# A change to a kernel

A Trainium2 kernel in Tile for eight cores. Each change is traced through the code before it is run; then its result is given, and at the end why.

## The inputs

From the reference program:

~~~python
D_MODEL = 1024
BATCH = 1
SEQ = 128
DEPTH = 2
DEC_BATCH = 1
DEC_SEQ = 512
PAST_LEN = 128
GRID_W = 64
POOL_WINDOWS = (2, 4, 8, 16)
POOL_WIDTH = D_MODEL // 4
POOL_GROUP = POOL_WIDTH // len(POOL_WINDOWS)
HEAD_DIM = 64
N_HEADS = (D_MODEL // 2) // HEAD_DIM
N_KV_HEADS = 2
GQA_GROUP = N_HEADS // N_KV_HEADS
ATTN_WIDTH = N_HEADS * HEAD_DIM
KV_WIDTH = N_KV_HEADS * HEAD_DIM
WINDOW = 128
BLOCK = 128
ROPE_THETA = 10000.0
HY_WIDTH = D_MODEL - POOL_WIDTH - ATTN_WIDTH
HY_ORDER = 2
HY_EMB_DIM = 33
HY_FILTER_HIDDEN = 64
HY_MOD_SHIFT = 0.05
D_FF = 2816
IN_WIDTH = POOL_WIDTH + ATTN_WIDTH + 2 * KV_WIDTH + (HY_ORDER + 1) * HY_WIDTH
N_MOD = 9
NORM_EPS = 1e-6
NEG_INF = -1e30
kernel_name = "hybrid_pool_swa_hyena_diffusion_step"
F32 = jnp.float32
~~~

The reference program's inputs, by name, type and shape, before any split over the cores:

~~~text
x_prompt: bfloat16 [1, 128, 1024]
x_sample: bfloat16 [1, 512, 1024]
cache_k: bfloat16 [1, 2, 128, 2, 64]
cache_v: bfloat16 [1, 2, 128, 2, 64]
c: bfloat16 [1, 1024]
c_ctx: bfloat16 [1024]
ada_w: bfloat16 [2, 1024, 9216]
ada_b: bfloat16 [2, 9216]
norm_w: bfloat16 [2, 3, 1024]
ffn_wg: bfloat16 [2, 2, 1024, 2816]
ffn_wu: bfloat16 [2, 2, 1024, 2816]
ffn_wd: bfloat16 [2, 2, 2816, 1024]
w_in: bfloat16 [2, 1024, 1792]
w_out: bfloat16 [2, 1024, 1024]
pool_w: bfloat16 [2, 4, 64, 64]
pool_scale: bfloat16 [2, 256]
q_norm: bfloat16 [2, 64]
k_norm: bfloat16 [2, 64]
attn_sink: bfloat16 [2, 8]
hy_short_w: bfloat16 [2, 3, 768]
hy_short_b: bfloat16 [2, 768]
hy_f_w1: bfloat16 [2, 33, 64]
hy_f_b1: bfloat16 [2, 64]
hy_f_w2: bfloat16 [2, 64, 64]
hy_f_b2: bfloat16 [2, 64]
hy_f_w3: bfloat16 [2, 64, 1024]
hy_f_b3: bfloat16 [2, 1024]
hy_sin_freq: bfloat16 [2, 2, 64]
hy_decay: bfloat16 [2, 2, 256]
hy_bias: bfloat16 [2, 2, 256]
~~~

## The kernel

This version passes the check below. Parts that the changes do not touch are left out, as marked.

~~~python
import math
import numpy as np
import ml_dtypes
import concourse.bass as bass
import concourse.tile as tile
from concourse import mybir
BF = mybir.dt.bfloat16
HF = mybir.dt.float16
F32 = mybir.dt.float32
I32 = mybir.dt.int32
ALU = mybir.AluOpType
ACT = mybir.ActivationFunctionType
AX = mybir.AxisListType
ALL = ("core_a", "core_b", "hbm")
GROUPS = [list(range(8))]
bf16 = ml_dtypes.bfloat16
EPS = 1e-6
RMAGIC = float(0x5F3759DF)
def input_shard_spec():
    return {
        "c": (None, ALL),
        "c_ctx": (ALL,),
        "ada_w": (None, ALL, None),
        "ffn_wg": (None, None, None, ALL),
        "ffn_wu": (None, None, None, ALL),
        "ffn_wd": (None, None, ALL, None),
    }
def _rsqrt_poly():
    v = np.exp(np.linspace(0, np.log(4.0), 20001)).astype(np.float32)
    i = v.view(np.int32).astype(np.float64)
    y0 = np.rint(i * -0.5 + RMAGIC).astype(np.int32).view(np.float32).astype(np.float64)
    e = v * y0 * y0
    lo, hi = e.min(), e.max()
    k = 400
    x = 0.5 * (lo + hi) + 0.5 * (hi - lo) * np.cos(np.pi * (np.arange(k) + 0.5) / k)
    c2, c1, c0 = np.polyfit(x, x ** -0.5, 2, w=x ** 0.5)
    return float(c0), float(c1), float(c2)
def _tables():
    T = {}
    T["ident"] = np.eye(128).astype(bf16)
    T["ones"] = np.full((128, 128), 1.0 / 1024).astype(bf16)
    T["epsr"] = np.full((1, 256), 1.0).astype(bf16)
# ... lines 43 to 51 left out
    sin = np.zeros((512, 64))
    for h, pos in enumerate((t // 64, t % 64)):
        ang = pos[:, None] * inv[None, :]
        cos[:, h * 32:h * 32 + 16] = np.cos(ang)
# ... lines 56 to 61 left out
    for g, win in enumerate((2, 4, 8, 16)):
        for L in (512, 128):
            P = np.zeros((L, L))
# ... lines 65 to 77 left out
    for L, nm in ((512, "dft"), (128, "dftp")):
        n = 2 * L
        ang = 2 * np.pi * ((np.arange(L)[:, None] * np.arange(L)[None, :]) % n) / n
        C = np.cos(ang)
        S = np.sin(ang)
        S[:, 0] = (-1.0) ** np.arange(L)
        full = np.stack([C, S, S.T]).reshape(3, L // 128, 128, L).transpose(2, 0, 1, 3).reshape(128, -1)
        T[nm] = full.astype(bf16)
    z = []
    tr = []
# ... lines 88 to 102 left out
MANUAL = {mybir.EngineType.PE, mybir.EngineType.DVE, mybir.EngineType.Activation, mybir.EngineType.Pool}
class Stream:
    def __init__(self, name, cond, chunk, idx):
        self.name, self.cond, self.chunk, self.idx = name, cond, chunk, idx
        self.prio = 0
def kernel(tc, ins, outs):
    nc = tc.nc
    V, S, PE, SY, GP = nc.vector, nc.scalar, nc.tensor, nc.sync, nc.gpsimd
    c0, c1, c2 = _rsqrt_poly()
    sc2 = math.sqrt(c2)
    T = {k: nc.inline_tensor(v, name="tab_" + k) for k, v in _tables().items()}
# ... lines 114 to 118 left out
    with ExitStack() as es:
        cst = es.enter_context(tc.sbuf_pool(name="cst", bufs=1))
        wk = es.enter_context(tc.sbuf_pool(name="wk", bufs=2))
        ps = es.enter_context(tc.psum_pool(name="ps", bufs=2))
        def mx(shape, dt=F32, name="mx"):
            return ps.tile(shape, dt, name=name, tag="mx", bufs=4)
        def load(shape, dt, name, src, eng=None, tag=None, bufs=1, pool=None, **kw):
            t_ = (pool or cst).tile(shape, dt, name=name, tag=tag or name, bufs=bufs)
            (eng or SY).dma_start(out=t_[:] if "o" not in kw else kw["o"](t_), in_=src)
            return t_
        flip = [0]
        def evac(out, in_, scale=None, bias=None):
            flip[0] ^= 1
            if flip[0]:
                if scale is None and bias is None:
                    S.copy(out, in_)
                else:
                    S.activation(out, in_, ACT.Identity, scale=1.0 if scale is None else scale, bias=0.0 if bias is None else bias)
            else:
                if scale is None and bias is None:
                    V.tensor_copy(out, in_)
                elif bias is None:
                    V.tensor_scalar(out, in_, scale, None, ALU.mult)
                else:
                    V.tensor_scalar(out, in_, scale, bias, ALU.mult, ALU.add)
        def rsqrt(v_ap, p, n, nm, premul=1.0):
            y = wk.tile([128, n], F32, name="rs_y" + nm)
            a = wk.tile([128, n], F32, name="rs_a" + nm)
            e = wk.tile([128, n], F32, name="rs_e" + nm)
            r = wk.tile([128, n], F32, name="rs_r" + nm)
            V.tensor_scalar(y[:p].bitcast(I32), v_ap.bitcast(I32), -0.5, RMAGIC, ALU.mult, ALU.add)
            V.scalar_tensor_tensor(a[:p], y[:p], sc2, v_ap, ALU.mult, ALU.mult)
            V.tensor_tensor(e[:p], a[:p], y[:p], ALU.mult)
            V.scalar_tensor_tensor(a[:p], e[:p], c1 / sc2, e[:p], ALU.add, ALU.mult)
            V.scalar_tensor_tensor(r[:p], a[:p], c0, y[:p], ALU.add, ALU.mult)
            return r
        def coll(out, in_, stream, rearrange=None, repeat=None):
            with tc.collective(replica_groups=GROUPS, shared_outs=[out], sems=1, stream=stream) as cc:
                (recv,) = cc.sems
                inc = cc.remote_dma_broadcast_einops(out, in_, remote_sem=recv, rearrange=rearrange, repeat=repeat)
                cc.wait_inc(recv, inc, acquire=[out])
        cb = cst.tile([128, 2], BF, name="cb")
        S.dma_start(out=cb[:, 0:1], in_=ins["c_ctx"].rearrange("(p o) -> p o", o=1))
        S.dma_start(out=cb[:, 1:2], in_=ins["c"].rearrange("o p -> p o"))
        ident = load([128, 128], BF, "ident", T["ident"][:, :])
        identh = cst.tile([128, 128], HF, name="identh")
        V.tensor_copy(identh[:], ident[:])
        ada = [cst.tile([128, 9216], BF, name="ada0", tag="ada")]
        SY.dma_start(out=ada[0][:, 0:3072], in_=ins["ada_w"][0, :, 0:3072])
        xs = []
        for j in (0, 1):
            xs.append(load([128, 1024], BF, f"xs{j}", ins["x_sample"][0, 128 * j:128 * j + 128, :], pool=wk, tag=f"rcvS{j}"))
        st1 = cst.tile([128, 128], BF, name="st1")
        st2 = cst.tile([128, 128], BF, name="st2")
        V.memset(st1[:], 0.0)
        V.memset(st2[:], 0.0)
        SY.dma_start(out=st1[0:72, :], in_=ins["ada_b"][0].rearrange("(r f) -> r f", f=128))
        SY.dma_start(out=st1[72:120, :], in_=ins["norm_w"].rearrange("l i (r f) -> (l i r) f", f=128))
        wts = {}
        def load_ffn(l, i):
            g_ = load([128, 8, 352], BF, f"wg{l}{i}", ins["ffn_wg"][l, i].rearrange("(k p) f -> p k f", p=128), tag="wg", bufs=2)
            u_ = load([128, 8, 352], BF, f"wu{l}{i}", ins["ffn_wu"][l, i].rearrange("(k p) f -> p k f", p=128), tag="wu", bufs=2)
            d_ = cst.tile([128, 3, 1024], BF, name=f"wd{l}{i}", tag="wd", bufs=2)
            SY.dma_start(out=d_[:, 0:2, :], in_=ins["ffn_wd"][l, i, 0:256, :].rearrange("(k p) f -> p k f", p=128))
            SY.dma_start(out=d_[0:96, 2, :], in_=ins["ffn_wd"][l, i, 256:352, :])
            wts["f", l, i] = (g_, u_, d_)
        for j in (2, 3):
            xs.append(load([128, 1024], BF, f"xs{j}", ins["x_sample"][0, 128 * j:128 * j + 128, :], pool=wk, tag=f"rcvS{j}"))
        xs.append(load([128, 1024], BF, "xp", ins["x_prompt"][0], pool=wk, tag="rcvP"))
        load_ffn(0, 0)
        xo = wk.tile([80, 1024], BF, name="xo", tag="sndP", bufs=1)
        for j in range(4):
            SY.dma_start(out=xo[16 * j:16 * j + 16, :], in_=ins["x_sample"][0, bass.ds(pid * 16 + 128 * j, 16), :])
        SY.dma_start(out=xo[64:80, :], in_=ins["x_prompt"][0, bass.ds(pid * 16, 16), :])
        SY.dma_start(out=ada[0][:, 3072:9216], in_=ins["ada_w"][0, :, 3072:9216])
        ones = load([128, 128], BF, "ones", T["ones"][:, :])
        def load_win(l):
            wq = cst.tile([128, 8, 192], BF, name=f"wq{l}", tag="wq")
            wb = cst.tile([128, 8, 128], BF, name=f"wb{l}", tag="wb")
            wi = ins["w_in"][l].rearrange("(k p) f -> p k f", p=128)
            SY.dma_start(out=wb[:, :, 0:32], in_=wi[:, :, bass.ds(pid * 32, 32)])
            SY.dma_start(out=wb[:, :, 32:64], in_=wi[:, :, bass.ds(pid * 32 + 1536, 32)])
            SY.dma_start(out=wb[:, :, 64:96], in_=wi[:, :, bass.ds(pid * 32 + 1024, 32)])
            SY.dma_start(out=wb[:, :, 96:128], in_=wi[:, :, bass.ds(pid * 32 + 1280, 32)])
            SY.dma_start(out=wq[:, :, 0:64], in_=wi[:, :, bass.ds(pid * 64 + 256, 64)])
            SY.dma_start(out=wq[:, :, 64:128], in_=wi[:, :, bass.ds(kvh * 64 + 768, 64)])
            SY.dma_start(out=wq[:, :, 128:192], in_=wi[:, :, bass.ds(kvh * 64 + 896, 64)])
            wts["in", l] = (wq, wb)
        load_win(0)
        NR = 12
# ... lines 209 to 222 left out
        SY.dma_start(out=st2[0:72, :], in_=ins["ada_b"][1].rearrange("(r f) -> r f", f=128))
        mask = load([128, 256], BF, "mask", T["mask"][:, :])
        rope = load([128, 512], F32, "rope", T["rope"][:, :])
        zt = load([66, 640], BF, "zt", T["zt"][:, :])
        trow = load([128, 640], F32, "trow", T["trow"][0:1, :].partition_broadcast(128).rearrange("p o f -> p (o f)"))
        pair = load([128, 128], F32, "pair", T["pair"][:, :])
        fw1 = cst.tile([66, 2, 64], BF, name="fw1")
        fw2 = cst.tile([128, 2, 64], BF, name="fw2")
        fw3 = cst.tile([64, 2, 128], BF, name="fw3")
# ... lines 232 to 234 left out
        for l in range(2):
            SY.dma_start(out=fw3[:, l].rearrange("h (d c) -> h d c", d=4), in_=ins["hy_f_w3"][l].rearrange("h (d c) -> h d c", d=4)[:, :, bass.ds(pid * 32, 32)])
        dft = load([128, 3, 4, 512], BF, "dft", T["dft"][:, :].rearrange("p (a b c) -> p a b c", a=3, b=4))
        dftp = load([128, 3, 1, 128], BF, "dftp", T["dftp"][:, :].rearrange("p (a b c) -> p a b c", a=3, b=1))
        band = load([128, 704], BF, "band", T["band"][bass.ds(grp, 1), :, :].rearrange("o p f -> p (o f)"))
        qkn = cst.tile([128, 2, 128], BF, name="qkn")
        sinkb = cst.tile([128, 2], BF, name="sinkb")
        kcr = cst.tile([128, 2, 64], BF, name="kcr")
        vcr = cst.tile([128, 2, 64], BF, name="vcr")
        wo = []
        pw = cst.tile([32, 2, 64], BF, name="pw")
        for l in range(2):
# ... lines 247 to 251 left out
            w_ = cst.tile([128, 1024], BF, name=f"wo{l}")
# ... lines 253 to 257 left out
        epsb = cst.tile([1, 128], BF, name="epsb")
        epsr = cst.tile([1, 16], BF, name="epsr")
        V.memset(epsb[:], 1.0)
        V.memset(epsr[:], EPS)
        scb = cst.tile([128, 2], BF, name="scb")
        S.activation(scb[:], cb[:], ACT.Silu)
        col1 = cst.tile([128, 120], F32, name="col1")
        pt = mx([128, 128], BF, name="ptr")
        PE.transpose(pt[:, 0:120], st1[0:120, :], ident[0:120, 0:120])
        V.tensor_copy(col1[:], pt[:, 0:120])
        modv = {}
        SSt, SHt, GGt = {}, {}, {}
        def mod_stage(l, j0, j1, nm, bias_col):
            n = j1 - j0
            yield 0, 0, {"mx": 1}
            mp = mx([128, n * 16], name="modp")
            for j in range(n * 8):
                PE.matmul(mp[:, 2 * j:2 * j + 2], ada[l][:, (j0 * 8 + j) * 128:(j0 * 8 + j + 1) * 128], scb[:], start=True, stop=True)
            ms = cst.tile([128, n * 16], F32, name="ms" + nm)
            yield 0.03 * n * 8, 0
            V.tensor_copy(ms[:], mp[:])
            em.rel()
            mr = wk.tile([128, 8, n * 16], F32, name="mr" + nm, tag="mr", bufs=1)
            coll(mr[:], ms[:], "mod", repeat="R p f -> S p R f")
            yield 0, 4.5
            m1 = cst.tile([128, n * 16], F32, name="m1" + nm)
            V.tensor_reduce(m1[:], mr[:].rearrange("p r f -> p f r"), AX.X, ALU.add)
            mm = cst.tile([128, n, 8, 2], F32, name="mm" + nm)
            V.tensor_tensor(mm[:], m1[:].rearrange("p (a b c) -> p a b c", a=n, b=8),
                            bias_col.rearrange("p (a b) -> p a b", a=n).unsqueeze(3).to_broadcast([128, n, 8, 2]), ALU.add)
            for j in range(j0, j1):
                i, kind = divmod(j, 3)
                src = mm[:, j - j0]
                if kind == 0:
                    SHt[l, i] = src
                elif kind == 1:
                    t_ = cst.tile([128, 8, 2], F32, name=f"ss{l}{i}")
                    V.scalar_tensor_tensor(t_[:], src, 1.0, col1[:, 72 + (l * 3 + i) * 8:72 + (l * 3 + i) * 8 + 8].unsqueeze(2).to_broadcast([128, 8, 2]), ALU.add, ALU.mult)
                    SSt[l, i] = t_
                else:
                    if i != 1:
                        t_ = cst.tile([128, 8, 2], F32, name=f"gg{l}{i}")
                        V.tensor_scalar(t_[:], src, 0.5, None, ALU.mult)
                        GGt[l, i] = t_
                    else:
                        GGt[l, i] = src
                    em.set(("mod", l, i), 0.5)
        class Emitter:
            def __init__(self):
                self.tasks = []
                self.ev = {}
                self.t = 0.0
                self.live = 0
                self.held = {}
            def add(self, gen, prio, need=()):
                self.tasks.append([prio, len(self.tasks), 0.0, tuple(need), gen, 0, None])
            def rel(self, n=1):
                self.live -= n
            def set(self, name, delay=0.0):
                self.ev[name] = self.t + delay
            def run(self):
                while self.tasks:
# ... lines 320 to 339 left out
                    except StopIteration:
                        self.tasks.remove(k)
                        continue
                    cost, delay, o = r if len(r) == 3 else (r[0], r[1], {})
                    self.t += cost
                    k[2] = self.t + delay
                    k[3] = tuple(o.get("need", ()))
                    k[5] = o.get("mx", 0)
                    k[6] = o.get("lock")
                    if "unlock" in o:
                        del self.held[o["unlock"]]
                    if "prio" in o:
                        k[0] = o["prio"]
                    for e in o.get("set", ()):
                        self.ev[e] = k[2]
        em = Emitter()
        def start_stream(s):
            xt = s.xt
            ss = wk.tile([128, 1], F32, name="ss0")
            v = wk.tile([128, 1], F32, name="v0")
            junk = wk.tile([128, 1024], BF, name="junk", tag="hc", bufs=1)
            if s.idx % 2 == 0:
                S.activation(junk[:], xt[:], ACT.Square, accum_out=ss[:])
            else:
                V.scalar_tensor_tensor(junk[:], xt[:], 1.0, xt[:], ALU.mult, ALU.mult, accum_out=ss[:])
            V.tensor_scalar(v[:], ss[:], 1.0 / 1024, EPS, ALU.mult, ALU.add)
            r = rsqrt(v[:], 128, 1, "s")
            xn = wk.tile([128, 1024], BF, name="xn", tag="snd" + s.name, bufs=1)
            V.tensor_scalar(xn[:], xt[:], r[:], None, ALU.mult)
            yield 0, 2.5, {"need": [] if s.idx < 2 else [("mod", 0, 0)], "mx": 0 if s.idx < 2 else 1}
            h = wk.tile([128, 8, 128], HF, name="h" + s.name, bufs=1)
            p_ = ps.tile([128, 8, 128], BF, name="xtp", tag="dn" if s.idx < 2 else "mx", bufs=2 if s.idx < 2 else 4)
            for d in range(8):
                PE.transpose(p_[:, d, :], xn[:, 128 * d:128 * d + 128], ident[:])
            yield 0.6, 0.1, {"need": [("mod", 0, 0)]}
            for d in range(8):
                if d % 2:
                    S.activation(h[:, d, :], p_[:, d, :], ACT.Identity, scale=SSt[0, 0][:, d, s.cond:s.cond + 1], bias=SHt[0, 0][:, d, s.cond:s.cond + 1])
                else:
                    V.tensor_scalar(h[:, d, :], p_[:, d, :], SSt[0, 0][:, d, s.cond:s.cond + 1], SHt[0, 0][:, d, s.cond:s.cond + 1], ALU.mult, ALU.add)
            s.h = lambda d: h[:, d, :]
            if s.idx >= 2:
                em.rel()
            yield 0, 1.0
        def send(s, snd, banks, g):
            for e in range(4):
                S.activation(snd[:, :, e, :], banks[0][:, e, :].rearrange("p (r j) -> p r j", r=8), ACT.Identity, scale=g[:, e, s.cond:s.cond + 1], bias=0.0)
            V.tensor_tensor(snd[:, :, 4:8, :].rearrange("p r d j -> p d r j"), banks[1][:].rearrange("p d (r j) -> p d r j", r=8),
                            g[:, 4:8, s.cond:s.cond + 1].unsqueeze(3).to_broadcast([128, 4, 8, 16]), ALU.mult)
        def ffn(s, l, i):
            wg_, wu_, wd_ = wts["f", l, i // 2]
            hm = wk.tile([128, 3, 128], BF, name="hm")
            sg = wk.tile([128, 3, 128], BF, name="sg")
            for b, w_ in enumerate((wg_, wu_)):
                yield 0, 0, {"lock": "gu"[b]}
                acc = ps.tile([128, 3, 128], F32, name="gu"[b], bufs=1)
# ... lines 396 to 404 left out
                else:
                    V.tensor_tensor(hm[:, 0:2, :], sg[:, 0:2, :], acc[:, 0:2, :], ALU.mult)
                    V.tensor_tensor(hm[0:96, 2, :], sg[0:96, 2, :], acc[0:96, 2, :], ALU.mult)
                yield 0.45, 0.05 if b == 0 else 0.75, {"unlock": "gu"[b], "prio": s.prio - (3, 7)[b], "need": [] if b == 0 else [("mod", l, i)]}
            banks = [ps.tile([128, 4, 128], F32, name="dn", bufs=2) for _ in range(2)]
            for b in range(2):
                for f in range(3):
                    m = 128 if f < 2 else 96
                    for e in range(4):
                        d = 4 * b + e
                        PE.matmul(banks[b][:, e, :], wd_[0:m, f, 128 * d:128 * d + 128], hm[0:m, f, :], start=(f == 0 and e == 0), stop=(f == 2), skip_group_check=True)
            s.snd = wk.tile([128, 8, 8, 16], BF, name="snd" + s.name, bufs=1)
            send(s, s.snd, banks, GGt[l, i])
            em.set(("ffn", s.name, l, i))
            yield 1.35, 0
        def exchange(s, l, i):
            base = s.prio
            rcv = wk.tile([128, 8, 128], BF, name="rcv" + s.name, bufs=1)
            coll(rcv[:], s.snd[:].rearrange("p s d j -> p s (d j)"), "x" + s.name, rearrange="R p S f -> S p R f")
            l2, i2 = (l, i + 1) if i < 2 else (l + 1, 0)
            yield 0, 0.9 + 4.0, {"prio": base - 50}
            t1 = wk.tile([128, 4, 128], BF, name="t1")
            V.tensor_tensor(t1[:], rcv[:, 0:4, :], rcv[:, 4:8, :], ALU.add)
            t2 = wk.tile([128, 2, 128], BF, name="t2")
            V.tensor_tensor(t2[:], t1[:, 0:2, :], t1[:, 2:4, :], ALU.add)
            t3 = wk.tile([128, 128], F32, name="t3")
            V.tensor_tensor(t3[:], t2[:, 0, :], t2[:, 1, :], ALU.add)
            xn = wk.tile([128, 8, 16], F32, name="x" + s.name)
            V.tensor_tensor(xn[:].rearrange("p d j -> p (d j)"), s.x[:].rearrange("p d j -> p (d j)"), t3[:], ALU.add)
            s.x = xn
            if l2 == 2:
                yield 0, 1.6
                return
            sq = wk.tile([128, 8, 16], BF, name="sq")
            S.activation(sq[:], xn[:], ACT.Square)
            yield 0, 2.0, {"need": [("mod", l2, i2)], "mx": 1}
            vps = mx([128, 16], name="vps")
            PE.matmul(vps[:], epsb[:], epsr[:, 0:16], start=True, stop=False)
            for d in range(8):
                PE.matmul(vps[:], ones[:], sq[:, d, :], start=False, stop=(d == 7))
            xm = wk.tile([128, 8, 16], F32, name="xm")
            cd = s.cond
            V.tensor_tensor(xm[:], xn[:], SSt[l2, i2][:, :, cd:cd + 1].to_broadcast([128, 8, 16]), ALU.mult)
            yield 0.25, 0.1
            r = rsqrt(vps[:], 128, 16, "x")
            em.rel()
            xr = wk.tile([128, 8, 16], F32, name="xr")
            V.tensor_tensor(xr[:], xm[:], r[:].unsqueeze(1).to_broadcast([128, 8, 16]), ALU.mult)
            ho = wk.tile([128, 8, 16], HF, name="ho" + s.name, bufs=1)
            V.tensor_tensor(ho[:], xr[:], SHt[l2, i2][:, :, cd:cd + 1].to_broadcast([128, 8, 16]), ALU.add)
            yield 0, 0.6
            hr = wk.tile([128, 8, 8, 16], HF, name="h" + s.name, bufs=1)
            coll(hr[:].rearrange("p r d j -> p r (d j)"), ho[:].rearrange("p d j -> p (d j)"), "x" + s.name, repeat="R p f -> S p R f")
            s.h = lambda d: hr[:, :, d, :]
            s.hr = hr
            yield 0, 1.2 + 4.0, {"prio": base}
        RNG = ((0, 512), (512, 128))
        MAGIC = 12582912.0
        cols = cst.tile([128, 96], F32, name="cols")
        sinkf = cst.tile([128, 2], F32, name="sinkf")
        sink8 = cst.tile([128, 2], F32, name="sink8")
        kcT = cst.tile([64, 2, 128], BF, name="kcT")
        coef = {}
        ropew = {}
        def col(l, r, p0=0, p1=128):
            return cols[p0:p1, 72 + NR * l + r:72 + NR * l + r + 1]
        def prep0():
            yield 0, 0, {"mx": 1}
            pt2 = mx([128, 128], BF, name="ptr2")
            PE.transpose(pt2[:, 0:96], st2[0:96, :], ident[0:96, 0:96])
            V.tensor_copy(cols[:], pt2[:, 0:96])
            V.tensor_copy(sinkf[:], sinkb[:])
            V.tensor_scalar(sink8[:], sinkf[:], 8.0, None, ALU.mult)
            em.rel()
            yield 0.2, 1.0, {"set": ["prep0"]}
        def prep(l):
            cn = wk.tile([128, 4, 2, 64], F32, name="cn", bufs=1)
            sn = wk.tile([128, 4, 2, 64], F32, name="sn", bufs=1)
            w_ = qkn[:, l, :].rearrange("p (t d) -> p t d", t=2)
            for t_ in range(2):
                V.tensor_tensor(cn[:, :, t_, :], rope[:, 0:256].rearrange("p (a d) -> p a d", a=4), w_[:, t_, :].unsqueeze(1).to_broadcast([128, 4, 64]), ALU.mult)
                for h in range(2):
                    for x_ in range(2):
                        o = 32 * h + 16 * x_
                        o2 = 32 * h + 16 * (1 - x_)
                        V.tensor_tensor(sn[:, :, t_, o:o + 16], rope[:, 256:512].rearrange("p (a d) -> p a d", a=4)[:, :, o:o + 16], w_[:, t_, o2:o2 + 16].unsqueeze(1).to_broadcast([128, 4, 16]), ALU.mult)
            ropew[l] = (cn, sn)
            wpl = cst.tile([64, 1024], BF, name=f"wpl{l}", tag="wpl")
            SY.dma_start(out=wpl[:], in_=ins["w_out"][l, bass.ds(grp * 64, 64), :])
            yield 0, 0, {"mx": 2}
            pk = mx([128, 256], BF, name="pk")
            PE.transpose(pk[0:64, 0:128], kcr[:, l, :], ident[:])
            V.tensor_copy(kcT[:, l, :], pk[0:64, 0:128])
            pp_ = mx([128, 64], BF, name="ppw")
            PE.transpose(pp_[0:64, 0:32], pw[:, l, :], ident[0:32, 0:32])
            pwT = wk.tile([64, 32], BF, name="pwT")
            V.tensor_scalar(pwT[:], pp_[0:64, 0:32], col(l, 11, 0, 64), None, ALU.mult)
            em.rel(2)
            yield 0.2, 2.5, {"mx": 2}
            for h in range(2):
                pf = mx([128, 512], name="pf")
                PE.matmul(pf[0:32, :], pwT[:], wpl[:, 512 * h:512 * h + 512], start=True, stop=True)
                evac(wo[l][0:32, 512 * h:512 * h + 512], pf[0:32, :])
            em.rel(2)
            yield 0.6, 0.6, {"set": [("prep", l)]}
        def filters(l):
            nd = wk.tile([128, 1], F32, name="nd")
            V.scalar_tensor_tensor(nd[:], col(l, 1), -1.0, col(l, 1), ALU.mult, ALU.min)
            dk = wk.tile([128, 640], F32, name="dk", bufs=1)
            S.activation(dk[:], trow[:], ACT.Exp, scale=nd[:])
            V.tensor_scalar(dk[:], dk[:], 0.05, None, ALU.add)
            fr = wk.tile([64, 2], F32, name="fr")
            fb = wk.tile([64, 2], F32, name="fb")
            V.tensor_scalar(fr[:], cols[0:64, 72 + NR * l + 5:72 + NR * l + 7], 1.0 / (2 * math.pi), None, ALU.mult)
            V.tensor_tensor(fb[:], fr[:], cols[0:64, 72 + NR * l + 3:72 + NR * l + 5], ALU.mult)
            def sine(p_, q, w, out):
                t_ = wk.tile([64, 512], F32, name="fa", bufs=1)
                V.tensor_scalar(t_[:, 0:w], p_, fr[:, q:q + 1], fb[:, q:q + 1], ALU.mult, ALU.add)
                r_ = wk.tile([64, 512], F32, name="fr_", bufs=1)
                V.tensor_scalar(r_[:, 0:w], t_[:, 0:w], MAGIC, MAGIC, ALU.add, ALU.subtract)
                V.tensor_tensor(t_[:, 0:w], t_[:, 0:w], r_[:, 0:w], ALU.subtract)
                S.activation(out, t_[:, 0:w], ACT.Sin, scale=6.283185)
            kf = wk.tile([128, 640], F32, name="kf", bufs=1)
            asum = wk.tile([128, 2], F32, name="asum")
            for q, (o, w) in enumerate(RNG):
# ... lines 530 to 532 left out
                h1 = wk.tile([64, 512], F32, name="fh1", tag="fr_", bufs=1)
                yield 0.25, 0.1
                sine(p1[0:64, 0:w], 0, w, h1[:, 0:w])
                em.rel()
                hl = wk.tile([128, 512], BF, name="fhl", bufs=1)
                yield 0, 2.0
# ... lines 539 to 544 left out
                h2 = wk.tile([64, 512], BF, name="fh2", bufs=1)
                sine(p2[0:64, 0:w], 1, w, h2[:, 0:w])
                em.rel()
                yield 0, 2.8, {"mx": 1}
                p3 = mx([128, 512], name="fp3")
# ... lines 550 to 553 left out
                V.tensor_reduce(asum[:, q:q + 1], kf[:, o:o + w], AX.X, ALU.add, apply_absolute_value=True)
                em.rel()
                yield 0, 1.2
            yield 0, 0, {"mx": 1}
            pa = mx([128, 2], name="pa")
            PE.matmul(pa[:], pair[:], asum[:], start=True, stop=True)
            rk = wk.tile([128, 2], F32, name="rk")
            yield 0.1, 0.2
            V.tensor_scalar(rk[:], pa[:], 1e-6, None, ALU.add)
            em.rel()
            V.reciprocal(rk[:], rk[:])
            kn = wk.tile([128, 640], BF, name="kn", bufs=1)
            for q, (o, w) in enumerate(RNG):
                V.tensor_scalar(kn[:, o:o + w], kf[:, o:o + w], rk[:, q:q + 1], None, ALU.mult)
                V.tensor_tensor(kn[0:64, o:o + 1], kn[0:64, o:o + 1], col(l, 2, 0, 64), ALU.add)
            yield 0, 1.6, {"mx": 1}
            pT = mx([128, 5, 128], BF, name="pkT")
            for a in range(5):
                PE.transpose(pT[:, a, :], kn[:, 128 * a:128 * a + 128], ident[:])
            kT_ = wk.tile([128, 5, 128], BF, name="kT_", bufs=1)
            yield 0.4, 0.1
            S.copy(kT_[:], pT[:])
            em.rel()
            sm = wk.tile([128, 5, 64], BF, name="fsm", bufs=1)
            df = wk.tile([128, 5, 64], BF, name="fdf", bufs=1)
# ... lines 579 to 582 left out
            for q, (nt, tb, base) in enumerate(((4, dft, 0), (1, dftp, 4))):
# ... lines 584 to 598 left out
                k1 = cst.tile([128, 2, 2 * nt, 32], F32, name=f"k1{l}{q}")
                k2 = cst.tile([128, 2, 2 * nt, 32], F32, name=f"k2{l}{q}")
# ... lines 601 to 611 left out
        def mixer_in(s, l):
# ... lines 613 to 619 left out
            hc = wk.tile([128, 8, 128], HF, name="hc", bufs=1)
# ... lines 621 to 630 left out
            ss = wk.tile([128, 2], F32, name="qss")
            for t_ in range(2):
                jk = wk.tile([128, 64], F32, name="qjk")
                S.activation(jk[:], pq[:, t_, :], ACT.Square, accum_out=ss[:, t_:t_ + 1])
            S.copy(st["v"][:, c, :], pq[:, 2, :])
            rs = wk.tile([128, 2, 64], F32, name="rsn")
            if s.cond == 0:
                V.tensor_tensor(rs[:], pq[:, 0:2, :], qkn[:, l, :].rearrange("p (t d) -> p t d", t=2), ALU.mult)
            else:
                cn, sn = ropew[l]
                rc = wk.tile([128, 2, 64], F32, name="rc")
                r2 = wk.tile([128, 2, 64], F32, name="r2")
# ... lines 643 to 649 left out
            vv = wk.tile([128, 2], F32, name="qvv")
            V.tensor_scalar(vv[:], ss[:], 1.0 / 64, EPS, ALU.mult, ALU.add)
            r = rsqrt(vv[:], 128, 2, "q")
            qb = wk.tile([128, 2, 64], HF, name="qb")
            V.tensor_tensor(qb[:], rs[:], r[:].unsqueeze(2).to_broadcast([128, 2, 64]), ALU.mult)
            if s.cond == 0:
                V.tensor_copy(st["kv"][:, 0:64], qb[:, 1, :])
                V.tensor_copy(st["kv"][:, 64:128], st["v"][:, 0, :])
                kvr = wk.tile([128, 8, 128], BF, name="kvr", bufs=1)
# ... lines 659 to 672 left out
        def attn_block(l, st, cond, j, nblk):
# ... lines 674 to 676 left out
            W = nl + (128 if ctx else 0)
# ... lines 678 to 687 left out
            m = wk.tile([128, 1], F32, name="am")
            V.reduce_max(m[:], sp[:, 0:W], axis=AX.X)
            nb = wk.tile([128, 1], F32, name="anb")
            V.tensor_scalar(nb[:], m[:], sink8[:, l:l + 1], -0.125, ALU.max, ALU.mult)
            pr = wk.tile([128, 512], BF, name="pr")
            sm = wk.tile([128, 1], F32, name="asm")
            S.activation(pr[:, 0:W], sp[:, 0:W], ACT.Exp, bias=nb[:], scale=0.125, accum_out=sm[:])
            es_ = wk.tile([128, 1], F32, name="aes")
# ... lines 696 to 698 left out
            dn = wk.tile([128, 1], F32, name="adn")
            V.tensor_tensor(dn[:], sm[:], es_[:], ALU.add)
            V.reciprocal(dn[:], dn[:])
            pn = wk.tile([128, 512], BF, name="pn_")
            V.tensor_scalar(pn[:, 0:W], pr[:, 0:W], dn[:], None, ALU.mult)
            yield 0, 0.9, {"mx": 1}
            nb_ = W // 128
            pT = mx([128, 4, 128], BF, name="ppT")
            for a in range(nb_):
                PE.transpose(pT[:, a, :], pn[:, 128 * a:128 * a + 128], ident[:])
            yield 0.08 * nb_, 0
            pTs = wk.tile([128, 4, 128], BF, name="pTs")
            evac(pTs[:, 0:nb_, :], pT[:, 0:nb_, :])
            em.rel()
            yield 0, 0.6, {"mx": 1}
            op = mx([128, 128], name="op")
# ... lines 715 to 718 left out
            evac(st["YT"][64:128, 128 * j:128 * j + 128], op[64:128, :])
            em.rel()
            em.set(("att", l, cond, j), 0.5)
        def conv_step(l, st, cond, nt, c):
            lo = max(0, 128 * c - 1)
            hi = 128 * c + 127 if c < nt - 1 else 128 * nt
            up, uc = st["up"], st["uc"]
            ua = wk.tile([128, 130], F32, name="ua")
            w = hi - lo
            V.tensor_scalar(ua[:, 0:w], up[:, 1 + lo:1 + hi], col(l, 8), col(l, 10), ALU.mult, ALU.add)
            V.scalar_tensor_tensor(ua[:, 0:w], up[:, lo:hi], col(l, 7), ua[:, 0:w], ALU.mult, ALU.add)
            V.scalar_tensor_tensor(uc[:, lo:hi], up[:, 2 + lo:2 + hi], col(l, 9), ua[:, 0:w], ALU.mult, ALU.add)
        def hyena(l, st, cond, nt):
            q = 0 if nt == 4 else 1
            L = 128 * nt
            tb = dft if q == 0 else dftp
            uc = st["uc"]
            ut = wk.tile([128, nt, 128], BF, name=f"ut{nt}", bufs=1)
            for c in range(nt + 1):
                if c < nt:
                    yield 0, 0, {"need": [("up", l, cond, c)]}
                    conv_step(l, st, cond, nt, c)
                    yield 0, 1.3
                if c > 0:
                    yield 0, 0, {"mx": 1}
                    pT = mx([128, 128], BF, name="puT")
                    PE.transpose(pT[:], uc[:, 128 * c - 128:128 * c], ident[:])
                    S.copy(ut[:, c - 1, :], pT[:])
                    em.rel()
                    yield 0.08, 0.4
            yield 0, 0, {"need": [("coef", l)]}
            k1, k2 = coef[l, q]
            z = ut[:, :, 64:96]
            for o in range(2):
# ... lines 753 to 759 left out
                o1 = wk.tile([128, 2 * nt, 32], F32, name=f"o1{nt}", tag="o1", bufs=1)
                o2 = wk.tile([128, 2 * nt, 32], F32, name=f"o2{nt}", tag="o2", bufs=1)
                V.tensor_tensor(o1[:], zp[:], k1[:, o], ALU.mult)
                V.tensor_tensor(o2[:], zp[:], k2[:, o], ALU.mult)
                Y = wk.tile([128, 2 * nt, 32], BF, name=f"yf{nt}", tag="yf")
                V.tensor_tensor(Y[:, 0:nt, :], o1[:, 0:nt, :], o2[:, nt:2 * nt, :], ALU.subtract)
                V.tensor_tensor(Y[:, nt:, :], o2[:, 0:nt, :], o1[:, nt:2 * nt, :], ALU.add)
                em.rel()
                if o == 0:
                    yield 0, 0, {"mx": 1}
# ... lines 770 to 777 left out
                    S.copy(st["YT"][0:32, :], dp[0:32, 0:L])
                    em.rel()
                yield 0.07 * nt if o == 0 else 0, 0.3 + 0.25 * nt
                if o == 0:
# ... lines 782 to 788 left out
                    z1 = wk.tile([128, nt, 32], BF, name=f"z1{nt}")
                    V.tensor_tensor(z1[:], yp[:], ut[:, :, 96:128], ALU.mult)
                    z = z1
                    em.rel()
                    yield 0, 0.4
                else:
                    for a in range(nt):
# ... lines 796 to 800 left out
                        V.tensor_tensor(st["YT"][32:64, 128 * a:128 * a + 128], yp[32:64, :], uc[32:64, 128 * a:128 * a + 128], ALU.mult)
                        em.rel()
                        em.set(("hy", l, cond, a), 0.5)
        def out_proj(s, l):
            st = s.state(l)
            c = s.chunk
            yield 0, 0, {"need": [("hy", l, s.cond, c), ("att", l, s.cond, c), ("prep", l), ("mod", l, 1)], "prio": s.prio - 30}
            banks = [ps.tile([128, 4, 128], F32, name="dn", bufs=2) for _ in range(2)]
            for d in range(8):
                PE.matmul(banks[d // 4][:, d % 4, :], wo[l][:, 128 * d:128 * d + 128], st["YT"][:, 128 * c:128 * c + 128], start=True, stop=True)
            s.snd = wk.tile([128, 8, 8, 16], BF, name="snd" + s.name, bufs=1)
            send(s, s.snd, banks, GGt[l, 1])
            yield 0.5, 0
        states = {}
        def state(cond, l):
            if (cond, l) not in states:
                nt, nm = (4, "S") if cond else (1, "P")
                st = {
                    "qT": wk.tile([64, nt, 128], HF, name="qT" + nm, bufs=1),
                    "kT": wk.tile([64, nt, 128], HF, name="kT" + nm, bufs=1),
                    "v": wk.tile([128, nt, 64], BF, name="v" + nm, bufs=1),
                    "up": wk.tile([128, 128 * nt + 2], BF, name="up" + nm, bufs=1),
                    "uc": wk.tile([128, 128 * nt], BF, name="uc" + nm, bufs=1),
                    "YT": wk.tile([128, 128 * nt], BF, name="YT" + nm, bufs=1),
                }
                if not cond:
                    st["kv"] = wk.tile([128, 128], BF, name="kv" + nm, bufs=1)
                V.memset(st["up"][:, 0:1], 0.0)
                V.memset(st["up"][:, 128 * nt + 1:128 * nt + 2], 0.0)
                states[cond, l] = st
            return states[cond, l]
        def final(s):
            xb = wk.tile([128, 8, 16], BF, name="xb")
# ... lines 834 to 836 left out
            for d in range(8):
                PE.transpose(pf[0:16, d, :], xb[:, d, :], ident[:])
            xf = wk.tile([16, 1024], BF, name="xf", bufs=1)
            em.rel()
            S.copy(xf[:, 0:512], pf[0:16, 0:4].rearrange("p d j -> p (d j)"))
            V.tensor_copy(xf[:, 512:1024], pf[0:16, 4:8].rearrange("p d j -> p (d j)"))
            fr_ = cst.tile([16, 8, 1024], BF, name="fr" + s.name, tag="ada")
# ... lines 844 to 846 left out
            yield 0.4, 0
        def run_stream(s):
            yield from start_stream(s)
            for l in range(2):
                for i in (0, 1, 2):
                    s.prio = (100 * (3 * l + i) + 10 * s.idx) + (1000 if s.cond == 0 else 0)
                    yield 0, 0, {"prio": s.prio, "need": [("w", l, i)]}
                    if i == 1:
                        yield 0, 0, {"prio": s.prio - 40}
                        yield from mixer_in(s, l)
                        yield from out_proj(s, l)
                    else:
                        yield from ffn(s, l, i)
                    yield from exchange(s, l, i)
            yield from final(s)
        def loads():
            everyone = [s.name for s in streams]
            em.set(("w", 0, 0))
            em.set(("w", 0, 1))
            em.set(("w", 0, 2))
            yield 0, 0, {"need": [("ffn", n, 0, 0) for n in everyone]}
            load_ffn(1, 0)
            em.set(("w", 1, 0))
            yield 0, 0, {"need": [("win", n, 0) for n in everyone]}
            load_win(1)
            em.set(("w", 1, 1))
            yield 0, 0, {"need": [("ffn", n, 0, 2) for n in everyone]}
            load_ffn(1, 1)
            em.set(("w", 1, 2))
        def mods():
            yield from mod_stage(0, 0, 3, "a", col1[:, 0:24])
            yield from mod_stage(0, 3, 9, "b", col1[:, 24:72])
            ada.append(cst.tile([128, 9216], BF, name="ada1", tag="ada"))
            for q in range(3):
                SY.dma_start(out=ada[1][:, 3072 * q:3072 * q + 3072], in_=ins["ada_w"][1, :, 3072 * q:3072 * q + 3072])
            yield 0, 15, {"prio": 2000, "need": [("ffn", "P", 0, 0), "prep0"]}
            yield from mod_stage(1, 0, 9, "c", cols[:, 0:72])
        streams = [Stream(f"S{c}", 1, c, c) for c in range(4)] + [Stream("P", 0, 0, 4)]
        for s in streams:
            s.xt = xs[s.idx]
            s.state = lambda l, cond=s.cond: state(cond, l)
        po = mx([128, 8, 80], BF, name="po")
        for d in range(8):
            PE.transpose(po[:, d, :], xo[:, 128 * d:128 * d + 128], ident[0:80, 0:80])
        for s in streams:
            s.x = wk.tile([128, 8, 16], F32, name="x" + s.name)
            V.tensor_copy(s.x[:], po[:, :, 16 * s.idx:16 * s.idx + 16])
        em.add(mods(), -1000)
        em.add(loads(), -2000)
        em.set("small", 30)
        em.add(prep0(), 5, need=["small"])
        for s in streams:
            em.add(run_stream(s), -500 + s.idx)
        for l in range(2):
            em.add(filters(l), 40 if l == 0 else 3000, need=["prep0"] if l == 0 else [("coef", 0)])
            em.add(prep(l), 45 if l == 0 else 3001, need=["prep0"] if l == 0 else [("qk", 0, 1, 3)])
            for cond, nt in ((1, 4), (0, 1)):
                base = 100 * (3 * l + 1) + (1000 if cond == 0 else 0)
                em.add((lambda l=l, cond=cond, nt=nt: (yield from hyena(l, state(cond, l), cond, nt)))(), base - 45, need=[("up", l, cond, 0)])
                for j in range(nt):
                    em.add((lambda l=l, cond=cond, nt=nt, j=j: (yield from attn_block(l, state(cond, l), cond, j, nt)))(), base - 42 + j,
                           need=[("qk", l, cond, a) for a in range(max(0, j - 1), min(nt, j + 2))] + ["prep0", ("prep", l)])
        with tc.manual_schedule(engines=MANUAL):
            em.run()
~~~

## The check

Each version is built for the chip and then run in the instruction-level simulator with its race detector on. The run must end, and the outputs must be finite and agree with the reference within bounds. A version can fail by a data race, a semaphore race, a deadlock, NaN or inf, wrong values, a read of memory that it has not written, or a refusal by the build. The simulator fills memory that was never written with NaN and refuses most reads of bytes that still belong to an earlier tile. Tile gives a tile its slot at its first write; tiles of one tag take their slots in the order in which the code first writes them, while other ready work may be reordered; a deadlock over slots is found when the kernel is built.

## Change 1, to the kernel above

~~~diff
--- before.py
+++ after.py
@@ -164,7 +164,10 @@
         identh = cst.tile([128, 128], HF, name="identh")
         V.tensor_copy(identh[:], ident[:])
         ada = [cst.tile([128, 9216], BF, name="ada0", tag="ada")]
-        SY.dma_start(out=ada[0][:, 0:3072], in_=ins["ada_w"][0, :, 0:3072])
+        def load_ada(l, q0, q1):
+            for q in range(q0, q1):
+                SY.dma_start(out=ada[l][:, 1024 * q:1024 * q + 1024], in_=ins["ada_w"][l, :, 1024 * q:1024 * q + 1024])
+        load_ada(0, 0, 3)
         xs = []
         for j in (0, 1):
             xs.append(load([128, 1024], BF, f"xs{j}", ins["x_sample"][0, 128 * j:128 * j + 128, :], pool=wk, tag=f"rcvS{j}"))
@@ -176,21 +179,26 @@
         SY.dma_start(out=st1[72:120, :], in_=ins["norm_w"].rearrange("l i (r f) -> (l i r) f", f=128))
         wts = {}
         def load_ffn(l, i):
-            g_ = load([128, 8, 352], BF, f"wg{l}{i}", ins["ffn_wg"][l, i].rearrange("(k p) f -> p k f", p=128), tag="wg", bufs=2)
-            u_ = load([128, 8, 352], BF, f"wu{l}{i}", ins["ffn_wu"][l, i].rearrange("(k p) f -> p k f", p=128), tag="wu", bufs=2)
+            g_ = cst.tile([128, 8, 352], BF, name=f"wg{l}{i}", tag="wg", bufs=2)
+            u_ = cst.tile([128, 8, 352], BF, name=f"wu{l}{i}", tag="wu", bufs=2)
             d_ = cst.tile([128, 3, 1024], BF, name=f"wd{l}{i}", tag="wd", bufs=2)
-            SY.dma_start(out=d_[:, 0:2, :], in_=ins["ffn_wd"][l, i, 0:256, :].rearrange("(k p) f -> p k f", p=128))
-            SY.dma_start(out=d_[0:96, 2, :], in_=ins["ffn_wd"][l, i, 256:352, :])
+            for t_, nm in ((g_, "ffn_wg"), (u_, "ffn_wu")):
+                for k in range(0, 8, 2):
+                    SY.dma_start(out=t_[:, k:k + 2, :], in_=ins[nm][l, i].rearrange("(k p) f -> p k f", p=128)[:, k:k + 2, :])
+            for f in range(3):
+                m = 128 if f < 2 else 96
+                for h in range(2):
+                    SY.dma_start(out=d_[0:m, f, 512 * h:512 * h + 512], in_=ins["ffn_wd"][l, i, 128 * f:128 * f + m, 512 * h:512 * h + 512])
             wts["f", l, i] = (g_, u_, d_)
         for j in (2, 3):
             xs.append(load([128, 1024], BF, f"xs{j}", ins["x_sample"][0, 128 * j:128 * j + 128, :], pool=wk, tag=f"rcvS{j}"))
         xs.append(load([128, 1024], BF, "xp", ins["x_prompt"][0], pool=wk, tag="rcvP"))
         load_ffn(0, 0)
-        xo = wk.tile([80, 1024], BF, name="xo", tag="sndP", bufs=1)
+        xo = wk.tile([80, 1024], BF, name="xo", tag="kvr", bufs=1)
         for j in range(4):
             SY.dma_start(out=xo[16 * j:16 * j + 16, :], in_=ins["x_sample"][0, bass.ds(pid * 16 + 128 * j, 16), :])
         SY.dma_start(out=xo[64:80, :], in_=ins["x_prompt"][0, bass.ds(pid * 16, 16), :])
-        SY.dma_start(out=ada[0][:, 3072:9216], in_=ins["ada_w"][0, :, 3072:9216])
+        load_ada(0, 3, 9)
         ones = load([128, 128], BF, "ones", T["ones"][:, :])
         def load_win(l):
             wq = cst.tile([128, 8, 192], BF, name=f"wq{l}", tag="wq")
@@ -353,33 +361,40 @@
                     for e in o.get("set", ()):
                         self.ev[e] = k[2]
         em = Emitter()
+        def start_norm(group):
+            k = len(group)
+            ss = wk.tile([128, k], F32, name=f"ss{k}", bufs=1)
+            v = wk.tile([128, k], F32, name=f"v{k}", bufs=1)
+            for a, s in enumerate(group):
+                if s.idx % 2 == 0:
+                    junk = wk.tile([128, 1024], BF, name="junk", tag="t1")
+                    S.activation(junk[:], s.xt[:], ACT.Square, accum_out=ss[:, a:a + 1])
+                else:
+                    junk = wk.tile([128, 1024], BF, name="junk2", tag="hc", bufs=1)
+                    V.scalar_tensor_tensor(junk[:], s.xt[:], 1.0, s.xt[:], ALU.mult, ALU.mult, accum_out=ss[:, a:a + 1])
+            yield 0, 1.2 * ((k + 1) // 2)
+            V.tensor_scalar(v[:], ss[:], 1.0 / 1024, EPS, ALU.mult, ALU.add)
+            r = rsqrt(v[:], 128, k, f"s{k}")
+            for a, s in enumerate(group):
+                s.xn = wk.tile([128, 1024], BF, name="xn", tag="snd" + s.name, bufs=1)
+                V.tensor_scalar(s.xn[:], s.xt[:], r[:, a:a + 1], None, ALU.mult)
+            yield 0, 1.2 + 0.4 * k, {"set": [("xn", s.name) for s in group]}
         def start_stream(s):
-            xt = s.xt
-            ss = wk.tile([128, 1], F32, name="ss0")
-            v = wk.tile([128, 1], F32, name="v0")
-            junk = wk.tile([128, 1024], BF, name="junk", tag="hc", bufs=1)
-            if s.idx % 2 == 0:
-                S.activation(junk[:], xt[:], ACT.Square, accum_out=ss[:])
-            else:
-                V.scalar_tensor_tensor(junk[:], xt[:], 1.0, xt[:], ALU.mult, ALU.mult, accum_out=ss[:])
-            V.tensor_scalar(v[:], ss[:], 1.0 / 1024, EPS, ALU.mult, ALU.add)
-            r = rsqrt(v[:], 128, 1, "s")
-            xn = wk.tile([128, 1024], BF, name="xn", tag="snd" + s.name, bufs=1)
-            V.tensor_scalar(xn[:], xt[:], r[:], None, ALU.mult)
-            yield 0, 2.5, {"need": [] if s.idx < 2 else [("mod", 0, 0)], "mx": 0 if s.idx < 2 else 1}
+            yield 0, 0, {"need": [("xn", s.name)] + ([] if s.idx < 1 else [("mod", 0, 0)]), "mx": 0 if s.idx < 1 else 2}
+            xn = s.xn
             h = wk.tile([128, 8, 128], HF, name="h" + s.name, bufs=1)
-            p_ = ps.tile([128, 8, 128], BF, name="xtp", tag="dn" if s.idx < 2 else "mx", bufs=2 if s.idx < 2 else 4)
+            pp = [ps.tile([128, 4, 128], BF, name="xtp", tag="dn" if s.idx < 1 else "mx", bufs=2 if s.idx < 1 else 4) for _ in range(2)]
             for d in range(8):
-                PE.transpose(p_[:, d, :], xn[:, 128 * d:128 * d + 128], ident[:])
+                PE.transpose(pp[d // 4][:, d % 4, :], xn[:, 128 * d:128 * d + 128], ident[:])
             yield 0.6, 0.1, {"need": [("mod", 0, 0)]}
             for d in range(8):
-                if d % 2:
-                    S.activation(h[:, d, :], p_[:, d, :], ACT.Identity, scale=SSt[0, 0][:, d, s.cond:s.cond + 1], bias=SHt[0, 0][:, d, s.cond:s.cond + 1])
+                if d < 4:
+                    S.activation(h[:, d, :], pp[0][:, d, :], ACT.Identity, scale=SSt[0, 0][:, d, s.cond:s.cond + 1], bias=SHt[0, 0][:, d, s.cond:s.cond + 1])
                 else:
-                    V.tensor_scalar(h[:, d, :], p_[:, d, :], SSt[0, 0][:, d, s.cond:s.cond + 1], SHt[0, 0][:, d, s.cond:s.cond + 1], ALU.mult, ALU.add)
+                    V.tensor_scalar(h[:, d, :], pp[1][:, d - 4, :], SSt[0, 0][:, d, s.cond:s.cond + 1], SHt[0, 0][:, d, s.cond:s.cond + 1], ALU.mult, ALU.add)
             s.h = lambda d: h[:, d, :]
-            if s.idx >= 2:
-                em.rel()
+            if s.idx >= 1:
+                em.rel(2)
             yield 0, 1.0
         def send(s, snd, banks, g):
             for e in range(4):
@@ -419,6 +434,7 @@
             yield 1.35, 0
         def exchange(s, l, i):
             base = s.prio
+            yield 0, 0, {"need": ["own"]}
             rcv = wk.tile([128, 8, 128], BF, name="rcv" + s.name, bufs=1)
             coll(rcv[:], s.snd[:].rearrange("p s d j -> p s (d j)"), "x" + s.name, rearrange="R p S f -> S p R f")
             l2, i2 = (l, i + 1) if i < 2 else (l + 1, 0)
@@ -877,26 +893,35 @@
             yield from mod_stage(0, 0, 3, "a", col1[:, 0:24])
             yield from mod_stage(0, 3, 9, "b", col1[:, 24:72])
             ada.append(cst.tile([128, 9216], BF, name="ada1", tag="ada"))
-            for q in range(3):
-                SY.dma_start(out=ada[1][:, 3072 * q:3072 * q + 3072], in_=ins["ada_w"][1, :, 3072 * q:3072 * q + 3072])
+            load_ada(1, 0, 9)
             yield 0, 15, {"prio": 2000, "need": [("ffn", "P", 0, 0), "prep0"]}
             yield from mod_stage(1, 0, 9, "c", cols[:, 0:72])
         streams = [Stream(f"S{c}", 1, c, c) for c in range(4)] + [Stream("P", 0, 0, 4)]
         for s in streams:
             s.xt = xs[s.idx]
             s.state = lambda l, cond=s.cond: state(cond, l)
-        po = mx([128, 8, 80], BF, name="po")
-        for d in range(8):
-            PE.transpose(po[:, d, :], xo[:, 128 * d:128 * d + 128], ident[0:80, 0:80])
-        for s in streams:
-            s.x = wk.tile([128, 8, 16], F32, name="x" + s.name)
-            V.tensor_copy(s.x[:], po[:, :, 16 * s.idx:16 * s.idx + 16])
-        em.add(mods(), -1000)
+        def own_columns():
+            yield 0, 0, {"mx": 1}
+            po = mx([128, 8, 80], BF, name="po")
+            for d in range(8):
+                PE.transpose(po[:, d, :], xo[:, 128 * d:128 * d + 128], ident[0:80, 0:80])
+            for s in streams:
+                s.x = wk.tile([128, 8, 16], F32, name="x" + s.name)
+                V.tensor_copy(s.x[:], po[:, :, 16 * s.idx:16 * s.idx + 16])
+            em.rel()
+            em.set("own")
+        em.set("x0", 7)
+        em.set("late", 17)
+        em.add(own_columns(), -300, need=["late"])
+        em.add(mods(), -1000, need=["x0"])
         em.add(loads(), -2000)
-        em.set("small", 30)
+        em.set("small", 34)
         em.add(prep0(), 5, need=["small"])
         for s in streams:
             em.add(run_stream(s), -500 + s.idx)
+        em.set("x1", 10)
+        em.add(start_norm(streams[0:1]), -900, need=["x0"])
+        em.add(start_norm(streams[1:]), -800, need=["x1"])
         for l in range(2):
             em.add(filters(l), 40 if l == 0 else 3000, need=["prep0"] if l == 0 else [("coef", 0)])
             em.add(prep(l), 45 if l == 0 else 3001, need=["prep0"] if l == 0 else [("qk", 0, 1, 3)])
~~~

### Trace

1. The diff, hunk by hunk.
 - `load_ada` cuts the ada loads into 1024-column DMAs on SY; tag `ada`.
 - `load_ffn` fills `wg`, `wu`, `wd` (bufs=2) in pieces.
 - `xo` moves from tag `sndP` to tag `kvr`; the rest of ada0 goes through `load_ada(0, 3, 9)`.
 - `start_norm(group)` is new: tiles `ss1/ss4`, `v1/v4`, `rs_*s1/s4`, `junk` in tag `t1`, `junk2` in tag `hc`, `xn` in `snd*`.
 - `start_stream` waits on `("xn", name)` and uses two PSUM tiles, in `dn` for S0 and in `mx` for the others, with `rel(2)`.
 - `exchange` first waits on `own`.
 - `po` and the `s.x` copies move into the task `own_columns`.
 - `mods` waits on `x0`; events `x0`, `x1`, `late` are new and `small` moves to 34.

2. Do the ada pieces cover the same bytes? `load_ada(0,0,3)` writes columns 0:1024, 1024:2048, 2048:3072. `(0,3,9)` runs from 3072 to 9216, its last piece being 8192:9216. Stage "a" reads `(j0*8+j)*128` for j=0..23, ending at 3072; stage "b" reads 3072:9216. Layer 1 runs q=0..8 after `ada.append(...)`, so `ada[1]` exists by then. Coverage is exact.

3. Do the ffn pieces cover theirs? For `wg` and `wu`, k=0,2,4,6 writes blocks 0:2 to 6:8 of 8, with source and destination both [128,2,352]. For `wd`, f=0 reads rows 0:128, f=1 rows 128:256, f=2 rows 256:352 with m=96, in column halves 0:512 and 512:1024. The matmul reads `wd_[0:m, f, ...]` with m=96 at f=2, so partitions 96..127 of block 2 stay unwritten and unread. All the DMAs are plain ones of equal dtype from SY into SBUF, so no cast or transpose rule is touched. The tile names are kept and each tag still has two slots.

4. Can `xo` in tag `kvr` be overwritten early, or block the slot? `xo` is [80,1024] BF, 2048 bytes a partition; `kvr` is [128,8,128] BF, also 2048, and both say `bufs=1`. Its DMAs fill partitions 0:16 through 48:64 and 64:80, so all 80 rows are written. The only reader is the transpose loop in `own_columns`. `kvr` is made in `mixer_in` of stream P, which follows `exchange(P,0,0)`, and that begins with `yield 0, 0, {"need": ["own"]}`. Hence the transposes are emitted before any write of `kvr`, and Tile holds that first write until the readers of `xo` finish. Could a peer write `kvr` remotely before that? The lines that fill `kvr` are left out. The printed `coll` helper declares its receive tile in `shared_outs`, under which peers wait for the collective's ready signal, and the `rcv*` tags already pass from `xs` to a collective that way. No printed line opens a hole.

5. Is `sndP` still ordered? The tag now holds P's `xn`, then `s.snd`. `xn` is read by the eight transposes of `start_stream`, emitted before that stream's `ffn`. One slot suffices.

6. `start_norm` by hand. Group one is S0: `ss1` [128,1], S writes column 0. Group two is S1, S2, S3, P: V writes column 0 (idx 1), S column 1, V column 2, S column 3. All four columns are written before `V.tensor_scalar(v[:], ss[:], ...)`, and the columns do not overlap between the engines. The cross-engine wait comes from Tile's tracking of `ss`. `rsqrt(v[:], 128, k, ...)` has width k on every operand; each stream then uses `r[:, a:a+1]`, a [P,1] fp32 scalar. The index a matches in both loops.

7. Slots of the junk tiles. On tag `t1` (two slots) the writers are S0, S2 and P; P takes S0's slot after S0's write, in ScalarE order. The later `t1` of `exchange` has default bufs too. The tag grows from 1024 to 2048 bytes a slot, 2 KiB in all, and the extra `rs_*` tags are narrow columns. On `hc` (one slot) S1 and S3 both write from VectorE; `hc` proper is 2048 bytes, as is `junk2`. The total cannot be formed with lines left out, and the growth is small.

8. PSUM tiles in `start_stream`. Each `xtp` is [128,4,128] BF, 1024 bytes a partition, within one bank. Banks are 4 `mx`, 2 `dn`, 1 `g`, 1 `u`: eight, unchanged. Element d=0 goes to `pp[0][:,0]`, d=3 to `pp[0][:,3]`, d=4 to `pp[1][:,0]`, d=7 to `pp[1][:,3]`; the reads use `pp[0][:, d]` for d<4 and `pp[1][:, d-4]` otherwise. ScalarE reads one bank and VectorE the other, and the Trainium skill states that collisions are per bank and quadrant, so the two reads do not meet. A 2-byte transpose writes slots in pairs; runs of 128 with unit step stay whole.

9. Does S0 holding both `dn` slots across the wait on `("mod",0,0)` lock anything? ScalarE and VectorE are in manual order, so a later `dn` writer emitted with its `send` before S0's readers would be a cycle. `mods` uses only `mx`. With the printed costs, mods starts near 7 and sets the event near 12.7; S0's `xn` is due near 10.5 and its transposes end near 11.1. S1's `xn` is due near 15.2, after which it still needs transposes, evacuation and two up/gate steps before `dn`. S0's evacuation carries priority -500 and is ready well before. No `dn` writer precedes it.

10. Can the `mx` count jam? S1 to P ask for `"mx": 2` only once `("mod",0,0)` is set, so mod stage "a" never waits behind them. Each holds two over one yield whose need is already met, then `em.rel(2)`. Two streams fill the four slots, and both release without needing `mx`. The body of `run` is partly left out, but `prep` already uses a request of 2. `own_columns` asks for 1 and releases 1 before ending.

11. Who writes `s.x` before its first read? The readers are `exchange` and `final`. All five tiles are created and copied in `own_columns` before `em.set("own")`, and exchange waits for it. `own_columns` itself needs only `late` and one `mx`; nothing waiting on `own` holds an `mx` or a lock, since `ffn` unlocks "g" and "u" before it ends. No circular wait follows.

12. Remaining events: `x0`, `x1`, `late` and `small` are all set before `em.run()`. `("xn", name)` is set by the last yield of `start_norm`, for S0 in one group and for S1 to P in the other, so all five names appear. `xs` tiles in `rcv*` tags are read by both loops of `start_norm` before the stream's `rcv` is written.

13. Weighing: coverage, shapes, slots and counts close. The riskiest new access is `xo` sharing the single `kvr` slot with a tile whose filling lines are left out; it is closed by `{"need": ["own"]}` at the head of `exchange`. Next is S0 holding both `dn` banks, closed by its priority and by the later `xn` of the other streams. A small residue stays with the unseen space total and `run`. The forecast is a pass.

Verdict before the run: it passes the check (chance of passing: 87 in 100).

### Result

The version passed the check.

## Why change 1 passed

A near version deadlocked:

~~~text
concourse.bass_interp.DeadlockException: Deadlock detected!
Tile xn_395 (needed by I-396, InstTensorScalarPtr from kernel.py::376) is waiting for a slot of tag 'sndP' of pool 'wk' (bufs=1); all of that tag's slots are held by xo_149.
Tile mrb_467 (needed by I-468, InstRemoteDMABroadcastHostgenTriggerAnt from kernel.py::156) is waiting for a slot of tag 'mr' of pool 'wk' (bufs=1); all of that tag's slots are held by mra_311.
Tile xtp_493 (needed by I-498, InstMatmult from kernel.py::381) is waiting for a slot of tag 'mx' of pool 'ps' (bufs=4); all of that tag's slots are held by modp_416, xtp_481, xtp_482, xtp_492.
[cut]
~~~

From that version to this one:

~~~diff
--- before.py
+++ after.py
@@ -195,5 +195,5 @@
         xs.append(load([128, 1024], BF, "xp", ins["x_prompt"][0], pool=wk, tag="rcvP"))
         load_ffn(0, 0)
-        xo = wk.tile([80, 1024], BF, name="xo", tag="sndP", bufs=1)
+        xo = wk.tile([80, 1024], BF, name="xo", tag="kvr", bufs=1)
         for j in range(4):
             SY.dma_start(out=xo[16 * j:16 * j + 16, :], in_=ins["x_sample"][0, bass.ds(pid * 16 + 128 * j, 16), :])
@@ -362,18 +362,25 @@
                         self.ev[e] = k[2]
         em = Emitter()
+        def start_norm(group):
+            k = len(group)
+            ss = wk.tile([128, k], F32, name=f"ss{k}", bufs=1)
+            v = wk.tile([128, k], F32, name=f"v{k}", bufs=1)
+            for a, s in enumerate(group):
+                if s.idx % 2 == 0:
+                    junk = wk.tile([128, 1024], BF, name="junk", tag="t1")
+                    S.activation(junk[:], s.xt[:], ACT.Square, accum_out=ss[:, a:a + 1])
+                else:
+                    junk = wk.tile([128, 1024], BF, name="junk2", tag="hc", bufs=1)
+                    V.scalar_tensor_tensor(junk[:], s.xt[:], 1.0, s.xt[:], ALU.mult, ALU.mult, accum_out=ss[:, a:a + 1])
+            yield 0, 1.2 * ((k + 1) // 2)
+            V.tensor_scalar(v[:], ss[:], 1.0 / 1024, EPS, ALU.mult, ALU.add)
+            r = rsqrt(v[:], 128, k, f"s{k}")
+            for a, s in enumerate(group):
+                s.xn = wk.tile([128, 1024], BF, name="xn", tag="snd" + s.name, bufs=1)
+                V.tensor_scalar(s.xn[:], s.xt[:], r[:, a:a + 1], None, ALU.mult)
+            yield 0, 1.2 + 0.4 * k, {"set": [("xn", s.name) for s in group]}
         def start_stream(s):
-            xt = s.xt
-            ss = wk.tile([128, 1], F32, name="ss0")
-            v = wk.tile([128, 1], F32, name="v0")
-            junk = wk.tile([128, 1024], BF, name="junk", tag="hc", bufs=1)
-            if s.idx % 2 == 0:
-                S.activation(junk[:], xt[:], ACT.Square, accum_out=ss[:])
-            else:
-                V.scalar_tensor_tensor(junk[:], xt[:], 1.0, xt[:], ALU.mult, ALU.mult, accum_out=ss[:])
-            V.tensor_scalar(v[:], ss[:], 1.0 / 1024, EPS, ALU.mult, ALU.add)
-            r = rsqrt(v[:], 128, 1, "s")
-            xn = wk.tile([128, 1024], BF, name="xn", tag="snd" + s.name, bufs=1)
-            V.tensor_scalar(xn[:], xt[:], r[:], None, ALU.mult)
-            yield 0, 2.5, {"need": [] if s.idx < 1 else [("mod", 0, 0)], "mx": 0 if s.idx < 1 else 2}
+            yield 0, 0, {"need": [("xn", s.name)] + ([] if s.idx < 1 else [("mod", 0, 0)]), "mx": 0 if s.idx < 1 else 2}
+            xn = s.xn
             h = wk.tile([128, 8, 128], HF, name="h" + s.name, bufs=1)
             pp = [ps.tile([128, 4, 128], BF, name="xtp", tag="dn" if s.idx < 1 else "mx", bufs=2 if s.idx < 1 else 4) for _ in range(2)]
@@ -912,5 +919,8 @@
         em.add(prep0(), 5, need=["small"])
         for s in streams:
-            em.add(run_stream(s), -500 + s.idx, need=["x0"])
+            em.add(run_stream(s), -500 + s.idx)
+        em.set("x1", 10)
+        em.add(start_norm(streams[0:1]), -900, need=["x0"])
+        em.add(start_norm(streams[1:]), -800, need=["x1"])
         for l in range(2):
             em.add(filters(l), 40 if l == 0 else 3000, need=["prep0"] if l == 0 else [("coef", 0)])
~~~

The likeliest break is the slot of `xo`. Its only reader is the transpose loop of `own_columns`, which the code emits only after the event `late` at 17. The engines are under `manual_schedule`, so work emitted earlier stays ahead of those transposes.

With `xo` under `sndP`, P's `xn` needed the same single slot, and its write needs neither `late` nor `own`. The message shows it: `xn_395` waits for `sndP`, held by `xo_149`. That `InstTensorScalarPtr` then blocks VectorE, and likely behind it stand the copy that frees `modp_416` and the reduction that frees `mra_311`. PE meanwhile waits at I-498 for an `mx` slot, likely ahead of the transposes that would free `xo`. The ring closes.

`tag="kvr"` breaks it. The next tile of that tag is written in P's `mixer_in`, after `exchange(s, 0, 0)`, whose first yield needs `own`, set at the end of `own_columns`.

Moving `xn` into `start_norm` alone would likely not have sufficed: `x1` at 10 plus 1.2 * 2 makes that write ready at about 12.4, still before 17 (not run). In the kernel before the change the transposes of `xo` stood ahead of `em.run()`, which protected `sndP`.

The rule, that this tag has one slot (`bufs=1`) and a tile takes it at its first write, comes from the message and the check's own terms.

On a chip. No chip run of this version is shown, and a pass in the simulator leaves that open.

The trace in hindsight. The forecast was right. Step 4 decided it: it found that the next write of `kvr` comes after `exchange`, which needs `own`, and so after the reads of `xo`. Step 11 completes this, since nothing that `own_columns` waits for waits on `own`. One number is short. In step 9 the modulation event holds, 7 + 0.72 + 4.5 + 0.5 = 12.72, but 10 + 2.4 + 2.8 = 15.2 for S1's `xn` leaves out the matmuls of stage "b". `mods` resumes at 12.22, and its cost of 0.03 * 48 = 1.44 moves the emitter's clock to 13.66 before the second part of `start_norm`, ready at 12.4, is reached; adding 2.8 gives about 16.5, as far as the left-out lines of `run` allow. The later time only strengthens that step's conclusion. Step 5 listed the tenants of `sndP` without saying why `xo` had to leave. The fill of `kvr`, the space total and parts of `run` rested on left-out lines; the pass settles these for the build and the simulator.

To carry over. When the reads of a tile are moved later in a manually ordered schedule, check every later tile of its tag: if one is written before those reads are emitted and the tag has a single slot, the engines can wait on each other for ever.
